# A change to a kernel

A Trainium2 kernel in Tile for eight cores. Each change is traced through the code before it is run; then its result is given, and at the end why.

## The inputs

From the reference program:

~~~python
D_MODEL = 1024
BATCH = 1
SEQ = 1024
DEPTH = 1
MEM_LEN = 256
DIFF_HEADS = 8
DIFF_HEAD_DIM = 64
DIFF_V_DIM = 2 * DIFF_HEAD_DIM
DIFF_QK_WIDTH = DIFF_HEADS * 2 * DIFF_HEAD_DIM
DIFF_WIDTH = DIFF_HEADS * DIFF_V_DIM
CONV_WIDTH = D_MODEL
CONV_K = 3
MEM_HEADS = 4
MEM_HEAD_DIM = 256
MEM_WIDTH = MEM_HEADS * MEM_HEAD_DIM
N_BRANCH = 3
D_FF = 4 * D_MODEL
Q_BLOCK = 128
NORM_EPS = 1e-6
MASK_VALUE = -1e30
SPLIT_SIZES = (DIFF_QK_WIDTH, DIFF_QK_WIDTH, DIFF_WIDTH, 3 * CONV_WIDTH, MEM_WIDTH, N_BRANCH * D_MODEL)
SPLIT_POINTS = tuple(int(v) for v in np.cumsum(SPLIT_SIZES)[:-1])
PROJ_WIDTH = int(sum(SPLIT_SIZES))
kernel_name = "hybrid_diffattn_shortconv_memxattn_block"
_drawn_inputs = setup_float32
def setup_float32(seed: int = 0) -> dict:
    key = jax.random.key(0)
    ks = jax.random.split(key, 26)
    f32 = jnp.float32
    L = DEPTH
    def nrm(k, shape, scale):
        return jax.random.normal(k, shape, f32) * scale
    def gain(k, shape):
        return 1.0 + 0.05 * jax.random.normal(k, shape, f32)
    return {
        'x': nrm(ks[0], (BATCH, SEQ, D_MODEL), 1.0),
        'mem': nrm(ks[1], (BATCH, MEM_LEN, D_MODEL), 1.0),
        'norm_mix_g': gain(ks[2], (L, D_MODEL)),
        'norm_mem_g': gain(ks[3], (L, D_MODEL)),
        'w_in': nrm(ks[4], (L, D_MODEL, PROJ_WIDTH), D_MODEL ** -0.5),
        'b_gate': nrm(ks[5], (L, N_BRANCH * D_MODEL), 0.1),
        'q_norm_g': gain(ks[6], (L, DIFF_HEAD_DIM)),
        'k_norm_g': gain(ks[7], (L, DIFF_HEAD_DIM)),
        'lam_q1': nrm(ks[8], (L, DIFF_HEAD_DIM), 0.1),
        'lam_k1': nrm(ks[9], (L, DIFF_HEAD_DIM), 0.1),
        'lam_q2': nrm(ks[10], (L, DIFF_HEAD_DIM), 0.1),
        'lam_k2': nrm(ks[11], (L, DIFF_HEAD_DIM), 0.1),
        'subln_g': gain(ks[12], (L, DIFF_V_DIM)),
        'w_attn_o': nrm(ks[13], (L, DIFF_WIDTH, D_MODEL), DIFF_WIDTH ** -0.5),
        'conv_w': nrm(ks[14], (L, CONV_K, CONV_WIDTH), CONV_K ** -0.5),
        'w_conv_o': nrm(ks[15], (L, CONV_WIDTH, D_MODEL), CONV_WIDTH ** -0.5),
        'w_mem_kv': nrm(ks[16], (L, D_MODEL, 2 * MEM_WIDTH), D_MODEL ** -0.5),
        'mq_norm_g': gain(ks[17], (L, MEM_HEAD_DIM)),
        'mk_norm_g': gain(ks[18], (L, MEM_HEAD_DIM)),
        'w_mem_o': nrm(ks[19], (L, MEM_WIDTH, D_MODEL), MEM_WIDTH ** -0.5),
        'w_o': nrm(ks[20], (L, D_MODEL, D_MODEL), D_MODEL ** -0.5),
        'norm_mlp_g': gain(ks[21], (L, D_MODEL)),
        'w_mlp_in': nrm(ks[22], (L, D_MODEL, D_FF), D_MODEL ** -0.5),
        'w_mlp_out': nrm(ks[23], (L, D_FF, D_MODEL), D_FF ** -0.5),
    }
def setup_float32(seed=0):
    import zlib
    import numpy as np
    out = dict(_drawn_inputs(seed))
    spreads = {}
    factors = {'norm_mem_g': 8.0,
     'k_norm_g': 2.818,
     'lam_k1': 24.24,
     'lam_q2': 8.0,
     'subln_g': 12.867,
     'mq_norm_g': 8.0,
     'mk_norm_g': 8.0,
     'norm_mlp_g': 3.69}
    for name, (base, spread) in spreads.items():
        noise = np.random.default_rng([zlib.crc32(name.encode()), seed]).standard_normal(out[name].shape)
        drawn = base * np.exp(spread * noise) if base else spread * noise
        out[name] = __import__('jax').numpy.asarray(drawn.astype(out[name].dtype))
    for name, factor in factors.items():
        out[name] = (out[name] * factor).astype(out[name].dtype)
    return out
def setup_inputs():
    return {k: jnp.asarray(v).astype(jnp.bfloat16) for k, v in setup_float32(0).items()}
~~~

## The kernel

This version passes the check below.

~~~python
from concourse import bass, mybir
import concourse.tile as tile
AF = mybir.ActivationFunctionType
ALU = mybir.AluOpType
X = mybir.AxisListType.X
BF = mybir.dt.bfloat16
F32 = mybir.dt.float32
HF = mybir.dt.float16
ALL = ("core_a", "core_b", "hbm")
EPS = 1e-6
def input_shard_spec():
    return {
        "x": (None, ALL, None),
        "conv_w": (None, None, ALL),
    }
def kernel(tc: tile.TileContext, ins: dict, outs: list) -> None:
    nc = tc.nc
    out = outs[0]
    pe, act, dve, pool, sp = nc.tensor, nc.scalar, nc.vector, nc.gpsimd, nc.sync
    pid_s = sp.partition_id()
    pid_p = pool.partition_id()
    from contextlib import ExitStack
    with ExitStack() as es:
        cst = es.enter_context(tc.sbuf_pool(name="cst", bufs=1))
        wbp = es.enter_context(tc.sbuf_pool(name="wbp", bufs=11))
        wrk = es.enter_context(tc.sbuf_pool(name="wrk", bufs=2))
        psS = es.enter_context(tc.psum_pool(name="psS", bufs=2))
        psM = es.enter_context(tc.psum_pool(name="psM", bufs=2))
        psT = es.enter_context(tc.psum_pool(name="psT", bufs=1))
        psO = es.enter_context(tc.psum_pool(name="psO", bufs=1))
        ET = mybir.EngineType
        hT = [cst.tile([128, 8, 4, 128], HF, name=f"hT{i}") for i in range(2)]
        cm = cst.tile([128, 2, 8, 128], HF, name="cm")
        cvA, mmA = cm[:, 0], cm[:, 1]
        atA = cst.tile([128, 8, 128], HF, name="atA")
        gzA = cst.tile([128, 8, 3, 128], HF, name="gzA")
        ces = es.enter_context(ExitStack())
        cc = ces.enter_context(
            tc.collective(
                replica_groups=[list(range(8))],
                shared_outs=[t[:] for t in (*hT, cm, atA, gzA)],
                sems=6,
            )
        )
        def gather(dst, src, sem):
            inc = cc.remote_dma_broadcast_einops(dst, src, remote_sem=sem, repeat="R p f -> S p R f")
            cc.wait_inc(sem, inc, acquire=[dst])
        def a2a(dst, src, sem):
            inc = cc.remote_dma_broadcast_einops(dst, src, remote_sem=sem, rearrange="R P S F -> S P R F")
            cc.wait_inc(sem, inc, acquire=[dst])
        def dep(a, b, why):
            tc.add_manual_dep(a.ins, b.ins.name, mybir.DependencyInfo(mybir.DependencyClass.Sync, mybir.DependencyReason.DATA), reason=why)
        xo = cst.tile([128, 1024], BF, name="xo")
        memx = wbp.tile([128, 2, 1024], BF, name="wb")
        sp.dma_start(out=memx[:], in_=ins["mem"][0].rearrange("(t p) d -> p t d", p=128))
        sp.dma_start(out=xo[:], in_=ins["x"][0])
        act.preload_act_table_set("natural_log_exp_and_others")
        prA = cst.tile([16, 128], BF, name="prA")
        act.dma_start(out=prA[0:8, :], in_=ins["norm_mix_g"][0].rearrange("(j p) -> j p", p=128))
        act.dma_start(out=prA[8:16, :], in_=ins["norm_mem_g"][0].rearrange("(j p) -> j p", p=128))
        NPR = 23
        prB = cst.tile([NPR, 128], BF, name="prB")
        act.dma_start(out=prB[17:19, :], in_=ins["mq_norm_g"][0].rearrange("(j p) -> j p", p=128))
        act.dma_start(out=prB[19:21, :], in_=ins["mk_norm_g"][0].rearrange("(j p) -> j p", p=128))
        for r, n in ((14, "q_norm_g"), (15, "k_norm_g")):
            act.dma_start(out=prB[r:r + 1, :].rearrange("o (c d) -> o c d", c=2), in_=ins[n][0:1, None, :].to_broadcast([1, 2, 64]))
        head = pid_s // 2
        win = ins["w_in"][0].rearrange("(k p) c -> p k c", p=128)
        wkv = ins["w_mem_kv"][0].rearrange("(k p) c -> p k c", p=128)
        w4 = [wbp.tile([128, 4096], BF, name="wb")]
        wm = wbp.tile([128, 2, 8, 256], BF, name="wb")
        wmk, wmv = wm[:, 0], wm[:, 1]
        w4 += [wbp.tile([128, 4096], BF, name="wb") for _ in range(2)]
        wt = {}
        def load_in(n, off, wd, ti, o, col):
            wt[n] = w4[ti][:, o * 1024:(o + wd) * 1024].rearrange("p (k c) -> p k c", k=8)
            return sp.dma_start(out=wt[n], in_=win[:, :, bass.ds(col + off, 128 * wd)])
        c1, c2, c3 = pid_s * 128, head * 256, pid_s * 384
        sp.dma_start(out=wmk, in_=wkv[:, :, bass.ds(head * 256, 256)])
        sp.dma_start(out=wmv, in_=wkv[:, :, bass.ds(head * 256 + 1024, 256)])
        load_in("k", 1024, 1, 0, 0, c1)
        early = [load_in("q", 0, 1, 0, 1, c1), load_in("v", 2048, 1, 0, 2, c1)]
        early += [load_in("xc", 3072, 1, 1, 0, c1), load_in("gc", 5120, 1, 1, 1, c1), load_in("qm", 6144, 2, 1, 2, c2)]
        early += [load_in("g", 7168, 3, 2, 0, c3), load_in("gb", 4096, 1, 2, 3, c1)]
        big = {}
        chain = list(early)
        todo = []
        for n in ("w_mem_o", "w_conv_o", "w_attn_o", "w_o"):
            for i in range(2):
                todo.append(((n, i), ins[n][0].rearrange("(k p) c -> p k c", p=128)[:, i * 4:i * 4 + 4]))
        for i in range(8):
            todo.append((("w1", i), ins["w_mlp_in"][0].rearrange("(k p) c -> p k c", p=128)[:, :, i * 512:i * 512 + 512]))
        for i in range(8):
            todo.append((("w2", i // 4, i % 4), ins["w_mlp_out"][0].rearrange("(k p) c -> p k c", p=128)[:, i % 4 * 8:i % 4 * 8 + 8, i // 4 * 512:i // 4 * 512 + 512]))
        def load_big(*tags, after=None):
            for tag in tags:
                key, src = todo.pop(0)
                t = cst.tile([128, 4096], BF, name=tag) if tag else wbp.tile([128, 4096], BF, name="wb")
                d = sp.dma_start(out=t[:], in_=src)
                dep(d, chain[-2], "few loads in flight")
                if after:
                    dep(d, after, "exchanges first")
                chain.append(d)
                big[key] = t
        onef = cst.tile([128, 128], F32, name="onef")
        dve.memset(onef[:], 1.0)
        ident = cst.tile([128, 128], BF, name="ident")
        pool.affine_select(out=ident[:], in_=onef[:], compare_op=ALU.is_equal, fill=0.0, base=0, pattern=[[-1, 128]], channel_multiplier=1)
        idh = cst.tile([128, 128], HF, name="idh")
        pool.affine_select(out=idh[:], in_=onef[:], compare_op=ALU.is_equal, fill=0.0, base=0, pattern=[[-1, 128]], channel_multiplier=1)
        for r, c, n in ((21, 0, "lam_q1"), (21, 1, "lam_q2"), (22, 0, "lam_k1"), (22, 1, "lam_k2")):
            pool.dma_start(out=prB[r:r + 1, c * 64:c * 64 + 64], in_=ins[n][0:1, :])
        pool.dma_start(out=prB[16:17, :], in_=ins["subln_g"][0].rearrange("(j p) -> j p", p=128))
        pool.dma_start(out=prB[11:14, :], in_=ins["conv_w"][0])
        pool.dma_start(out=prB[3:11, :], in_=ins["norm_mlp_g"][0].rearrange("(j p) -> j p", p=128))
        pool.dma_start(out=prB[0:3, :], in_=ins["b_gate"][0, bass.ds(pid_p * 384, 384)].rearrange("(b c) -> b c", b=3))
        mask = cst.tile([128, 128], BF, name="mask")
        dve.memset(mask[:], 0.0)
        pool.affine_select(out=mask[:], in_=mask[:], compare_op=ALU.is_ge, fill=-1e30, base=0, pattern=[[-1, 128]], channel_multiplier=1)
        o256 = cst.tile([128, 128], HF, name="o256")
        dve.memset(o256[:], 1.0 / 256)
        obd = cst.tile([128, 128], HF, name="obd")
        dve.memset(obd[:], 0.0)
        dve.memset(obd[0:64, 0:64], 1.0 / 64)
        dve.memset(obd[64:128, 64:128], 1.0 / 64)
        o128 = cst.tile([128, 128], HF, name="o128")
        dve.memset(o128[:], 1.0 / 128)
        epst = cst.tile([128, 1], F32, name="epst")
        dve.memset(epst[:], EPS)
        B4 = cst.tile([128, 4, 1024], HF, name="B")
        q0, q1, kn = B4[:, 0], B4[:, 1], B4[:, 2]
        v = B4[:, 3].rearrange("p (a b) -> p a b", a=8)
        pool.memset(q0[64:128, :], 0.0)
        pool.memset(q1[0:64, :], 0.0)
        def rsqrt(dst, src, scale=1.0, bias=None):
            act.activation(out=dst, in_=src, func=AF.Ln, scale=scale, bias=epst[:] if bias is None else bias)
            act.activation(out=dst, in_=dst, func=AF.Exp, scale=-0.5)
        ms = ces.enter_context(ExitStack())
        ms.enter_context(tc.manual_schedule(engines={ET.PE, ET.Activation, ET.DVE}))
        EF = [cst.tile([128, 4, 1024], HF, name=n) for n in "EF"]
        junk = EF[0][:, 0]
        ss = cst.tile([128, 4], F32, name="ss")
        rs = cst.tile([128, 4], F32, name="rs")
        dg = cst.tile([128, 3, 128], HF, name="dg")
        gA = cst.tile([128, 16], F32, name="gA")
        A4 = cst.tile([128, 4, 1024], HF, name="A")
        memT = A4[:, 0:2].rearrange("p a (b c) -> p (a b) c", b=4)
        qmT, sqm = A4[:, 2].rearrange("p (a b) -> p a b", a=2), A4[:, 3].rearrange("p (a b) -> p a b", a=2)
        pw = psM.tile([128, 128], F32, name="pm")
        def warm(n):
            for i in range(n):
                pe.matmul(pw[:], lhsT=o256[:], rhs=o256[:], start=True, stop=True)
        warm(34)
        dve.scalar_tensor_tensor(EF[0][:, 1], memx[:, 0], 1.0, memx[:, 0], ALU.mult, ALU.mult, accum_out=ss[:, 1:2])
        act.activation(out=junk, in_=memx[:, 1], func=AF.Square, accum_out=ss[:, 2:3])
        rsqrt(rs[:, 1:3], ss[:, 1:3], 1.0 / 1024)
        dve.scalar_tensor_tensor(EF[0][:, 2], xo[:], 1.0, xo[:], ALU.mult, ALU.mult, accum_out=ss[:, 0:1])
        rsqrt(rs[:, 0:1], ss[:, 0:1], 1.0 / 1024)
        pt = psM.tile([128, 16], BF, name="pm")
        pe.transpose(pt[:], prA[:], ident[0:16, 0:16])
        xT = cst.tile([128, 8, 128], BF, name="xT")
        px = psO.tile([128, 8, 128], BF, name="po")
        for k in range(8):
            pe.transpose(px[:, k], xo[:, k * 128:k * 128 + 128], ident[:])
        warm(10)
        for t in range(2):
            dve.tensor_scalar(dg[:, 1 + t], ident[:], rs[:, 1 + t:2 + t], None, ALU.mult)
        dve.tensor_scalar(dg[:, 0], ident[:], rs[:, 0:1], None, ALU.mult)
        dve.tensor_copy(gA[:], pt[:])
        dve.tensor_copy(xT[:], px[:])
        mp = []
        for kh in (1, 0):
            pt = psS.tile([128, 4, 256], F32, name="S")
            mp.insert(0, pt)
            for k in range(4):
                for t in range(2):
                    kk = kh * 4 + k
                    pe.matmul(pt[:, k, t * 128:t * 128 + 128], lhsT=memx[:, t, kk * 128:(kk + 1) * 128], rhs=dg[:, 1 + t], start=True, stop=True)
        hTo = cst.tile([128, 8, 128], HF, name="hTo")
        hp = []
        for hf in range(2):
            pt = (psM, psT)[hf].tile([128, 4, 128], F32, name=("pm", "pt")[hf])
            hp.append(pt)
            for j in range(4):
                k = hf * 4 + j
                pe.matmul(pt[:, j], lhsT=xo[:, k * 128:(k + 1) * 128], rhs=dg[:, 0], start=True, stop=True)
        warm(6)
        def own(hf):
            h = dve.tensor_tensor(hTo[:, hf * 4:hf * 4 + 4], hp[hf][:], gA[:, hf * 4:hf * 4 + 4, None].to_broadcast([128, 4, 128]), ALU.mult)
            gather(hT[hf].rearrange("p R k r -> p R (k r)"), hTo[:, hf * 4:hf * 4 + 4].rearrange("p k r -> p (k r)"), cc.sems[hf])
            return h
        own(0)
        for k in (0, 2):
            dve.tensor_tensor(memT[:, k:k + 2], mp[0][:, k:k + 2], gA[:, 8 + k:10 + k, None].to_broadcast([128, 2, 256]), ALU.mult)
        for k in range(4, 8):
            act.mul(memT[:, k], mp[k // 4][:, k % 4], gA[:, 8 + k:9 + k])
        hold = own(1)
        for i, d in enumerate(early):
            dep(d, hold if i < 3 else early[i - 3], "gather first")
        def hrows(k, h0, nR):
            return hT[k // 4][:, h0:h0 + nR, k % 4, :]
        kmT = cst.tile([128, 2, 256], HF, name="kmT")
        sq = wrk.tile([128, 2, 256], HF, name="sqk")
        pk = psO.tile([128, 2, 256], F32, name="po")
        for d in range(2):
            for i, k in enumerate((4, 5, 6, 7, 0, 1, 2, 3)):
                pe.matmul(pk[:, d], lhsT=wmk[:, k, d * 128:d * 128 + 128], rhs=memT[:, k], start=i == 0, stop=i == 7)
        act.activation(out=sq[:], in_=pk[:], func=AF.Square)
        vm = cst.tile([128, 2, 256], HF, name="vm")
        pv = psT.tile([128, 2, 256], F32, name="pt")
        for m in range(2):
            for k in range(8):
                pe.matmul(pv[:, m], lhsT=memT[:, k, m * 128:m * 128 + 128], rhs=wmv[:, k], start=k == 0, stop=k == 7)
        act.copy(vm[:], pv[:])
        gB = cst.tile([128, NPR], F32, name="gB")
        pt = psM.tile([128, NPR], BF, name="pm")
        pe.transpose(pt[:], prB[:], ident[0:NPR, 0:NPR])
        dve.tensor_copy(gB[:], pt[:])
        sm = cst.tile([128, 16], F32, name="sm")
        dve.scalar_tensor_tensor(sm[:, 0:1], gB[:, 14:15], 0.125, gB[:, 15:16], ALU.mult, ALU.mult)
        dve.scalar_tensor_tensor(sm[:, 1:3], gB[:, 17:19], 1.0 / 16, gB[:, 19:21], ALU.mult, ALU.mult)
        dve.tensor_scalar(sm[:, 3:4], gB[:, 16:17], 0.8, None, ALU.mult)
        lp = cst.tile([128, 2], F32, name="lp")
        dve.memset(lp[:], 0.0)
        dve.tensor_tensor(lp[0:64, 0:1], gB[0:64, 21:22], gB[0:64, 22:23], ALU.mult)
        dve.tensor_tensor(lp[64:128, 1:2], gB[64:128, 21:22], gB[64:128, 22:23], ALU.mult)
        pn = psM.tile([128, 256], F32, name="pm")
        for d in range(2):
            pe.matmul(pn[:], lhsT=o256[:], rhs=sq[:, d], start=d == 0, stop=d == 1)
        rk = wrk.tile([128, 256], F32, name="rk")
        rsqrt(rk[:], pn[:])
        for d in range(2):
            dve.scalar_tensor_tensor(kmT[:, d], pk[:, d], sm[:, 1 + d:2 + d], rk[:], ALU.mult, ALU.mult)
        ms.close()
        ms.enter_context(tc.manual_schedule(engines={ET.PE}))
        def proj(p, lhs, h, ks=range(8)):
            for k in ks:
                pe.matmul(p, lhsT=lhs[:, k], rhs=hrows(k, 4 * h, 4), start=k == 0, stop=k == 7)
        pK = psS.tile([128, 2, 512], F32, name="S")
        for kk in (range(0, 4), range(4, 8)):
            for h in range(2):
                proj(pK[:, h], wt["k"], h, kk)
        sk = [wrk.tile([128, 512], HF, name="sqk") for _ in range(2)]
        for h in range(2):
            act.activation(out=sk[h][:], in_=pK[:, h], func=AF.Square)
        pl = psM.tile([128, 2], F32, name="pm")
        pe.matmul(pl[:], lhsT=onef[:], rhs=lp[:], start=True, stop=True)
        act.activation(out=sm[:, 4:6], in_=pl[:], func=AF.Exp)
        dve.scalar_tensor_tensor(sm[:, 6:7], sm[:, 5:6], -0.2, sm[:, 4:5], ALU.add, ALU.subtract)
        nlam = sm[:, 6:7]
        pQ = psS.tile([128, 2, 512], F32, name="S")
        for h in range(2):
            proj(pQ[:, h], wt["q"], h)
        for h in range(2):
            p2 = psM.tile([128, 512], F32, name="pm")
            pe.matmul(p2[:], lhsT=obd[:], rhs=sk[h][:], start=True, stop=True)
            r = wrk.tile([128, 512], F32, name="rk")
            rsqrt(r[:], p2[:])
            dve.scalar_tensor_tensor(kn[:, h * 512:h * 512 + 512], pK[:, h], sm[:, 0:1], r[:], ALU.mult, ALU.mult)
        sk = [wrk.tile([128, 512], HF, name="sqk") for _ in range(2)]
        for h in range(2):
            act.activation(out=sk[h][:], in_=pQ[:, h], func=AF.Square)
        for h in range(2):
            p = (psO if h else psT).tile([128, 4, 128], F32, name="po" if h else "pt")
            for t in range(4):
                for k in range(8):
                    pe.matmul(p[:, t], lhsT=hT[k // 4][:, h * 4 + t, k % 4, :], rhs=wt["v"][:, k], start=k == 0, stop=k == 7)
            act.copy(v[:, h * 4:h * 4 + 4], p[:])
        for g in range(2):
            cs = slice(g * 512, g * 512 + 512)
            p2 = (psT, psM)[g].tile([128, 512], F32, name=("pt", "pm")[g])
            pe.matmul(p2[:], lhsT=obd[:], rhs=sk[g][:], start=True, stop=True)
            r = wrk.tile([128, 512], F32, name="rk")
            rsqrt(r[:], p2[:])
            dve.tensor_tensor(q0[0:64, cs], pQ[0:64, g], r[0:64, :], ALU.mult)
            dve.tensor_tensor(q1[64:128, cs], pQ[64:128, g], r[64:128, :], ALU.mult)
        ms.close()
        load_big(*[None] * 9)
        hTq = cst.tile([128, 8, 8, 64], HF, name="hTq")
        par = pid_p % 2
        for k in range(8):
            pool.tensor_copy(hTq[:, k], hT[k // 4][:, :, k % 4, bass.ds(par * 64, 64)])
        icv = cst.tile([128, 2050], HF, name="icv")
        inner, cv = icv[:, 0:1026], icv[:, 1026:2050]
        dve.memset(inner[:, 0:2], 0.0)
        G4 = cst.tile([128, 4096], HF, name="G")
        gzS = G4[:, 0:3072].rearrange("p (s b r) -> p s b r", s=8, b=3)
        pTm = G4[:, 3072:4096].rearrange("p (m q) -> p m q", m=2)
        cvS = cst.tile([128, 8, 128], HF, name="cvS")
        mmS = cst.tile([128, 8, 2, 64], HF, name="mmS")
        rqm = cst.tile([128, 4], F32, name="rqm")
        xsv = {}
        def f_xc(h):
            p = psM.tile([128, 512], F32, name="pm")
            proj(p[:], wt["xc"], h)
            xsv[h] = wrk.tile([128, 512], HF, name="xs")
            act.copy(xsv[h][:], p[:])
        def f_gc(h):
            p = psM.tile([128, 512], F32, name="pm")
            proj(p[:], wt["gc"], h)
            dve.tensor_tensor(inner[:, 2 + h * 512:514 + h * 512], p[:], xsv[h][:], ALU.mult)
            if h:
                tap = cst.tile([128, 2, 1024], F32, name="tap")
                pool.tensor_scalar(tap[:, 0], inner[:, 0:1024], gB[:, 11:12], None, ALU.mult)
                pool.tensor_scalar(tap[:, 1], inner[:, 1:1025], gB[:, 12:13], None, ALU.mult)
                pool.tensor_tensor(tap[:, 0], tap[:, 0], tap[:, 1], ALU.add)
                pool.tensor_scalar(tap[:, 1], inner[:, 2:1026], gB[:, 13:14], None, ALU.mult)
                pool.tensor_tensor(cv, tap[:, 0], tap[:, 1], ALU.add)
        def f_gb(h):
            p = psM.tile([128, 4, 128], F32, name="pm")
            proj(p.rearrange("p a b -> p (a b)"), wt["gb"], h)
            dve.tensor_tensor(cvS[:, h * 4:h * 4 + 4], p[:], cv[:, h * 512:h * 512 + 512].rearrange("p (a b) -> p a b", a=4), ALU.mult)
            if h:
                a2a(cvA, cvS[:], cc.sems[2])
        def f_g(br, h):
            p = psM.tile([128, 4, 128], F32, name="pm")
            proj(p.rearrange("p a b -> p (a b)"), wt["g"][:, :, br * 128:br * 128 + 128], h)
            act.activation(out=gzS[:, h * 4:h * 4 + 4, br], in_=p[:], func=AF.Identity, bias=gB[:, br:br + 1])
            if br == 2 and h:
                a2a(gzA.rearrange("p s b r -> p s (b r)"), gzS.rearrange("p s b r -> p s (b r)"), cc.sems[5])
        def f_qm(d):
            p = psM.tile([128, 512], F32, name="pm")
            for k in range(8):
                pe.matmul(p[:], lhsT=wt["qm"][:, k, d * 128:d * 128 + 128], rhs=hTq[:, k].rearrange("p a b -> p (a b)"), start=k == 0, stop=k == 7)
            act.activation(out=sqm[:, d], in_=p[:], func=AF.Square)
            dve.tensor_copy(qmT[:, d], p[:])
            if d:
                load_big(None, "hTq")
        pms = {}
        def f_mS(t2):
            if t2 == 0:
                pr = psM.tile([128, 4], F32, name="pm")
                for t in range(4):
                    for d in range(2):
                        pe.matmul(pr[:, t:t + 1], lhsT=sqm[:, d, t * 128:t * 128 + 128], rhs=o256[:, 0:1], start=d == 0, stop=d == 1)
                rsqrt(rqm[:], pr[:])
            S = psM.tile([128, 2, 256], F32, name="pm")
            nm = wrk.tile([128, 2], F32, name="nmm")
            ls = wrk.tile([128, 2], F32, name="lsm")
            for u in range(2):
                t = t2 * 2 + u
                for d in range(2):
                    pe.matmul(S[:, u], lhsT=qmT[:, d, t * 128:t * 128 + 128], rhs=kmT[:, d], start=d == 0, stop=d == 1)
            dve.tensor_reduce(nm[:], S[:], X, ALU.max, negate=True)
            dve.tensor_tensor(nm[:], nm[:], rqm[:, t2 * 2:t2 * 2 + 2], ALU.mult)
            pm = wrk.tile([128, 2, 256], HF, name="pmm")
            for u in range(2):
                t = t2 * 2 + u
                act.activation(out=pm[:, u], in_=S[:, u], func=AF.Exp, scale=rqm[:, t:t + 1], bias=nm[:, u:u + 1], accum_out=ls[:, u:u + 1])
            pms[t2] = pm, ls
        def f_mT(t2):
            pm, ls = pms[t2]
            dve.reciprocal(ls[:], ls[:])
            ptm = psT.tile([128, 2, 2, 128], HF, name="pt")
            for u in range(2):
                dve.tensor_scalar(pm[:, u], pm[:, u], ls[:, u:u + 1], None, ALU.mult)
                for m in range(2):
                    pe.transpose(ptm[:, m, u], pm[:, u, m * 128:m * 128 + 128], idh[:])
            act.copy(pTm[:, :, t2 * 256:t2 * 256 + 256], ptm.rearrange("p m u q -> p m (u q)"))
        def f_mO():
            for e in range(2):
                p = psM.tile([128, 512], F32, name="pm")
                for m in range(2):
                    pe.matmul(p[:], lhsT=vm[:, m, e * 128:e * 128 + 128], rhs=pTm[:, m], start=m == 0, stop=m == 1)
                act.copy(mmS[:, :, e, :], p.rearrange("p (s r) -> p s r", r=64))
            a2a(mmA, mmS.rearrange("p s e r -> p s (e r)"), cc.sems[3])
            load_big("tap", "A")
        F = [(f_xc, 0), (f_gc, 0), (f_xc, 1), (f_gc, 1), (f_qm, 0), (f_qm, 1), (f_g, 0, 0), (f_mS, 0), (f_g, 0, 1), (f_mS, 1), (f_g, 1, 0),
             (f_mT, 0), (f_g, 1, 1), (f_mT, 1), (f_g, 2, 0), (f_mO,), (f_g, 2, 1), (f_gb, 0), (f_gb, 1)]
        plan = {7: (1, 1), 6: (1, 1), 5: (1, 1), 4: (1, 2), 3: (1, 1), 2: (2, 1), 1: (1, 2), 0: (1, 1)}
        assert sum(a + b for a, b in plan.values()) == len(F)
        def fill(n):
            for _ in range(n):
                f, *a = F.pop(0)
                f(*a)
        atS = cst.tile([128, 8, 128], HF, name="atS")
        pos = {}
        def scores(t):
            n = (t + 1) * 128
            m = n - 128
            w = EF[t % 2]
            nm = wrk.tile([128, 2], F32, name="nm")
            ls = wrk.tile([128, 2], F32, name="ls")
            if t < 4:
                S2 = psS.tile([128, 2, 512], F32, name="S")
            for c, qt in enumerate((q0, q1)):
                S = S2[:, c] if t < 4 else psS.tile([128, 1024], F32, name="S")
                lh = qt[:, t * 128:t * 128 + 128]
                for c0 in range(0, m, 512):
                    e = min(m, c0 + 512)
                    pe.matmul(S[:, c0:e], lhsT=lh, rhs=kn[:, c0:e], start=True, stop=True)
                pe.matmul(S[:, m:n], lhsT=lh, rhs=kn[:, m:n], start=True, stop=False)
                pe.matmul(S[:, m:n], lhsT=ident[:], rhs=mask[:], start=False, stop=True)
                if t >= 4:
                    dve.tensor_reduce(nm[:, c:c + 1], S[:, 0:n], X, ALU.max, negate=True)
                    act.activation(out=w[:, c, 0:n], in_=S[:, 0:n], func=AF.Exp, bias=nm[:, c:c + 1], accum_out=ls[:, c:c + 1])
            if t < 4:
                dve.tensor_reduce(nm[:], S2[:, :, 0:n], X, ALU.max, negate=True)
                for c in range(2):
                    act.activation(out=w[:, c, 0:n], in_=S2[:, c, 0:n], func=AF.Exp, bias=nm[:, c:c + 1], accum_out=ls[:, c:c + 1])
            return ls
        def combine(t, ls):
            n = (t + 1) * 128
            w = EF[t % 2]
            dve.reciprocal(ls[:], ls[:])
            dve.tensor_scalar(w[:, 0, 0:n], w[:, 0, 0:n], ls[:, 0:1], None, ALU.mult)
            dve.tensor_scalar(w[:, 1, 0:n], w[:, 1, 0:n], ls[:, 1:2], nlam, ALU.mult, ALU.mult)
            dve.tensor_tensor(w[:, 2, 0:n], w[:, 0, 0:n], w[:, 1, 0:n], ALU.add)
        def flip(t):
            w = EF[t % 2]
            pt = psT.tile([128, 8, 128], HF, name="pt")
            for b in range(t + 1):
                pe.transpose(pt[:, b], w[:, 2, b * 128:b * 128 + 128], idh[:])
            aT = w[:, 3].rearrange("p (a b) -> p a b", a=8)
            if t % 2 == 0:
                act.copy(aT[:, 0:t + 1], pt[:, 0:t + 1])
            else:
                dve.tensor_copy(aT[:, 0:t + 1], pt[:, 0:t + 1])
        def av(t):
            aT = EF[t % 2][:, 3].rearrange("p (a b) -> p a b", a=8)
            if t % 4 == 3:
                pos[t // 4] = psO.tile([128, 4, 128], F32, name="po")
            po = pos[t // 4]
            for b in range(t + 1):
                pe.matmul(po[:, t % 4], lhsT=v[:, b], rhs=aT[:, b], start=b == 0, stop=b == t)
        def subln_sq(t):
            so = wrk.tile([128, 512], HF, name="sqk")
            act.activation(out=so[:], in_=pos[t // 4].rearrange("p a b -> p (a b)"), func=AF.Square)
            return so
        def subln(t, so):
            p2 = psM.tile([128, 512], F32, name="pm")
            pe.matmul(p2[:], lhsT=o128[:], rhs=so[:], start=True, stop=True)
            r = wrk.tile([128, 512], F32, name="rk")
            rsqrt(r[:], p2[:])
            return dve.scalar_tensor_tensor(atS[:, t:t + 4].rearrange("p a b -> p (a b)"), pos[t // 4].rearrange("p a b -> p (a b)"), sm[:, 3:4], r[:], ALU.mult, ALU.mult)
        mmv = mmA.rearrange("p (h b) (e r) -> p h e b r", b=2, e=2)
        def oproj(p, n, src, js):
            for i, j in enumerate(js):
                for k in range(8):
                    w = big[n, k // 4].rearrange("p (k c) -> p k c", k=4)
                    pe.matmul(p[:, i], lhsT=w[:, k % 4, j * 128:j * 128 + 128], rhs=src(k), start=k == 0, stop=k == 7)
        mem_src, conv_src, attn_src = (lambda k: mmv[:, k // 2, k % 2]), (lambda k: cvA[:, k]), (lambda k: atA[:, k])
        so = None
        for t in range(7, -1, -1):
            ls = scores(t)
            fill(plan[t][0])
            if t < 7:
                flip(t + 1)
            fill(plan[t][1])
            if so:
                subln(4, so)
                so = None
            if t < 7:
                av(t + 1)
            if t == 3:
                so = subln_sq(4)
            combine(t, ls)
        ms.enter_context(tc.manual_schedule(engines={ET.PE}))
        flip(0)
        pMm = psS.tile([128, 8, 128], F32, name="S")
        pCv = psS.tile([128, 8, 128], F32, name="S")
        oproj(pMm[:, 0:1], "w_mem_o", mem_src, range(0, 1))
        av(0)
        so = subln_sq(0)
        oproj(pMm[:, 1:4], "w_mem_o", mem_src, range(1, 4))
        last_at = subln(0, so)
        oproj(pMm[:, 4:8], "w_mem_o", mem_src, range(4, 8))
        ms.close()
        a2a(atA[:], atS[:], cc.sems[4])
        load_big(None, None, "hT0", "hT1", "B", "E", "F", after=last_at)
        gate = gzA.rearrange("p s b r -> p (s b) r").rearrange("p (b k) r -> p b k r", b=3)
        for br in (2, 1, 0):
            act.activation(out=gate[:, br], in_=gate[:, br], func=AF.Sigmoid)
        oproj(pCv, "w_conv_o", conv_src, range(8))
        xgT = cst.tile([128, 8, 128], BF, name="hTo")
        gm = gB[:, 3:11]
        dve.tensor_tensor(xgT[:], xT[:], gm[:, :, None].to_broadcast([128, 8, 128]), ALU.mult)
        load_big(None, None)
        mg = cst.tile([128, 8, 128], BF, name="mg")
        dve.tensor_tensor(mg[:], pMm[:], gate[:, 2], ALU.mult)
        tmp = cst.tile([128, 8, 128], BF, name="mmS")
        dve.tensor_tensor(tmp[:], pCv[:], gate[:, 1], ALU.mult)
        dve.tensor_tensor(mg[:], mg[:], tmp[:], ALU.add)
        banks = [(psM, "pm"), (psM, "pm"), (psO, "po"), (psT, "pt")]
        for g in range(4):
            p = banks[g][0].tile([128, 2, 128], F32, name=banks[g][1])
            oproj(p, "w_attn_o", attn_src, (g * 2, g * 2 + 1))
            tmp = wrk.tile([128, 2, 128], BF, name="xs")
            dve.tensor_tensor(tmp[:], p[:], gate[:, 0, g * 2:g * 2 + 2], ALU.mult)
            dve.tensor_tensor(mg[:, g * 2:g * 2 + 2], mg[:, g * 2:g * 2 + 2], tmp[:], ALU.add)
        load_big(None, None)
        x2, x2g, sx, x2r = (cst.tile([128, 8, 128], BF, name=n) for n in ("cvS", "atS", "mmS", "icv"))
        for g in range(4):
            p = banks[g][0].tile([128, 2, 128], F32, name=banks[g][1])
            oproj(p, "w_o", lambda k: mg[:, k], (g * 2, g * 2 + 1))
            for u in range(2):
                j = g * 2 + u
                dve.scalar_tensor_tensor(x2g[:, j], p[:, u], gm[:, j:j + 1], xgT[:, j], ALU.mult, ALU.add)
            dve.tensor_tensor(x2[:, g * 2:g * 2 + 2], p[:], xT[:, g * 2:g * 2 + 2], ALU.add)
        hid = cst.tile([128, 32, 128], BF, name="G")
        for i in range(8):
            w = big["w1", i].rearrange("p (k c) -> p k c", k=8)
            p = psM.tile([128, 4, 128], F32, name="pm")
            for j in range(4):
                for k in range(8):
                    pe.matmul(p[:, j], lhsT=w[:, k, j * 128:j * 128 + 128], rhs=x2g[:, k], start=k == 0, stop=k == 7)
            rl = wrk.tile([128, 4, 128], BF, name="xs")
            act.activation(out=rl[:], in_=p[:], func=AF.Relu)
            dve.tensor_tensor(hid[:, i * 4:i * 4 + 4], rl[:], rl[:], ALU.mult)
            if i == 1:
                act.activation(out=sx[:], in_=x2[:], func=AF.Square)
                pt = psT.tile([128, 8, 128], BF, name="pt")
                for k in range(8):
                    pe.transpose(pt[:, k], x2[:, k], ident[:])
                act.copy(x2r[:], pt[:])
            if i == 2:
                pq = psO.tile([128, 1], F32, name="po")
                for k in range(8):
                    pe.matmul(pq[:], lhsT=sx[:, k], rhs=o256[:, 0:1], start=k == 0, stop=k == 7)
                r2 = cst.tile([128, 1], F32, name="r2")
                dve.tensor_scalar(r2[:], pq[:], 0.25, EPS, ALU.mult, ALU.add)
                dve.reciprocal(r2[:], r2[:])
        x2f = x2r.rearrange("p k c -> p (k c)")
        assert not todo
        oX, oY = cst.tile([128, 2, 8, 256], BF, name="hTq"), cst.tile([128, 2, 8, 256], BF, name="tap")
        outA = [oX[:, 0], oX[:, 1], oY[:, 1, :, 0:128], oY[:, 0], oY[:, 1, :, 128:256]]
        ces.close()
        cc = es.enter_context(
            tc.collective(replica_groups=[list(range(8))], shared_outs=[oX[:], oY[:]], sems=5, stream="fin"))
        orow = cst.tile([128, 1024], BF, name="mg")
        ov = out[0].rearrange("(r p) c -> p r c", p=128)
        for i, (c0, c1) in enumerate(((0, 256), (256, 512), (512, 640), (640, 896), (896, 1024))):
            nh = c0 // 512
            p = psM.tile([128, 512], F32, name="pm")
            for k in range(32):
                w = big["w2", nh, k // 8].rearrange("p (k c) -> p k c", k=8)
                pe.matmul(p[:, 0:c1 - c0], lhsT=hid[:, k], rhs=w[:, k % 8, c0 - nh * 512:c1 - nh * 512], start=k == 0, stop=k == 31)
            dve.scalar_tensor_tensor(orow[:, c0:c1], p[:, 0:c1 - c0], r2[:], x2f[:, c0:c1], ALU.mult, ALU.add)
            gather(outA[i], orow[:, c0:c1], cc.sems[i])
            sp.dma_start(out=ov[:, :, c0:c1], in_=outA[i])
~~~

## The check

Each version is built for the chip and then run in the instruction-level simulator with its race detector on. The run must end, and the outputs must be finite and agree with the reference within bounds. A version can fail by a data race, a semaphore race, a deadlock, NaN or inf, wrong values, a read of memory that it has not written, or a refusal by the build. The simulator fills memory that was never written with NaN and refuses most reads of bytes that still belong to an earlier tile. Tile gives a tile its slot at its first write; tiles of one tag take their slots in the order in which the code first writes them, while other ready work may be reordered; a deadlock over slots is found when the kernel is built.

## Change 1, to the kernel above

~~~diff
--- before.py
+++ after.py
@@ -12,6 +12,7 @@
     return {
         "x": (None, ALL, None),
         "conv_w": (None, None, ALL),
+        "mem": (None, "hbm", None),
     }
 def kernel(tc: tile.TileContext, ins: dict, outs: list) -> None:
     nc = tc.nc
@@ -29,7 +30,8 @@
         psT = es.enter_context(tc.psum_pool(name="psT", bufs=1))
         psO = es.enter_context(tc.psum_pool(name="psO", bufs=1))
         ET = mybir.EngineType
-        hT = [cst.tile([128, 8, 4, 128], HF, name=f"hT{i}") for i in range(2)]
+        hT = [cst.tile([128, 2, 8, 2, 128], HF, name=f"hT{i}") for i in range(2)]
+        kvA = cst.tile([128, 8, 512], HF, name="G")
         cm = cst.tile([128, 2, 8, 128], HF, name="cm")
         cvA, mmA = cm[:, 0], cm[:, 1]
         atA = cst.tile([128, 8, 128], HF, name="atA")
@@ -38,8 +40,8 @@
         cc = ces.enter_context(
             tc.collective(
                 replica_groups=[list(range(8))],
-                shared_outs=[t[:] for t in (*hT, cm, atA, gzA)],
-                sems=6,
+                shared_outs=[t[:] for t in (*hT, kvA, cm, atA, gzA)],
+                sems=9,
             )
         )
         def gather(dst, src, sem):
@@ -51,9 +53,9 @@
         def dep(a, b, why):
             tc.add_manual_dep(a.ins, b.ins.name, mybir.DependencyInfo(mybir.DependencyClass.Sync, mybir.DependencyReason.DATA), reason=why)
         xo = cst.tile([128, 1024], BF, name="xo")
-        memx = wbp.tile([128, 2, 1024], BF, name="wb")
-        sp.dma_start(out=memx[:], in_=ins["mem"][0].rearrange("(t p) d -> p t d", p=128))
+        memx = wbp.tile([128, 1024], BF, name="wb")
         sp.dma_start(out=xo[:], in_=ins["x"][0])
+        sp.dma_start(out=memx[:], in_=ins["mem"][0])
         act.preload_act_table_set("natural_log_exp_and_others")
         prA = cst.tile([16, 128], BF, name="prA")
         act.dma_start(out=prA[0:8, :], in_=ins["norm_mix_g"][0].rearrange("(j p) -> j p", p=128))
@@ -76,10 +78,10 @@
             wt[n] = w4[ti][:, o * 1024:(o + wd) * 1024].rearrange("p (k c) -> p k c", k=8)
             return sp.dma_start(out=wt[n], in_=win[:, :, bass.ds(col + off, 128 * wd)])
         c1, c2, c3 = pid_s * 128, head * 256, pid_s * 384
+        load_in("k", 1024, 1, 0, 0, c1)
         sp.dma_start(out=wmk, in_=wkv[:, :, bass.ds(head * 256, 256)])
-        sp.dma_start(out=wmv, in_=wkv[:, :, bass.ds(head * 256 + 1024, 256)])
-        load_in("k", 1024, 1, 0, 0, c1)
         early = [load_in("q", 0, 1, 0, 1, c1), load_in("v", 2048, 1, 0, 2, c1)]
+        early.append(sp.dma_start(out=wmv, in_=wkv[:, :, bass.ds(head * 256 + 1024, 256)]))
         early += [load_in("xc", 3072, 1, 1, 0, c1), load_in("gc", 5120, 1, 1, 1, c1), load_in("qm", 6144, 2, 1, 2, c2)]
         early += [load_in("g", 7168, 3, 2, 0, c3), load_in("gb", 4096, 1, 2, 3, c1)]
         big = {}
@@ -117,13 +119,13 @@
         mask = cst.tile([128, 128], BF, name="mask")
         dve.memset(mask[:], 0.0)
         pool.affine_select(out=mask[:], in_=mask[:], compare_op=ALU.is_ge, fill=-1e30, base=0, pattern=[[-1, 128]], channel_multiplier=1)
-        o256 = cst.tile([128, 128], HF, name="o256")
+        o256 = cst.tile([128, 128], BF, name="o256")
         dve.memset(o256[:], 1.0 / 256)
-        obd = cst.tile([128, 128], HF, name="obd")
+        obd = cst.tile([128, 128], BF, name="obd")
         dve.memset(obd[:], 0.0)
         dve.memset(obd[0:64, 0:64], 1.0 / 64)
         dve.memset(obd[64:128, 64:128], 1.0 / 64)
-        o128 = cst.tile([128, 128], HF, name="o128")
+        o128 = cst.tile([128, 128], BF, name="o128")
         dve.memset(o128[:], 1.0 / 128)
         epst = cst.tile([128, 1], F32, name="epst")
         dve.memset(epst[:], EPS)
@@ -144,18 +146,19 @@
         dg = cst.tile([128, 3, 128], HF, name="dg")
         gA = cst.tile([128, 16], F32, name="gA")
         A4 = cst.tile([128, 4, 1024], HF, name="A")
-        memT = A4[:, 0:2].rearrange("p a (b c) -> p (a b) c", b=4)
-        qmT, sqm = A4[:, 2].rearrange("p (a b) -> p a b", a=2), A4[:, 3].rearrange("p (a b) -> p a b", a=2)
+        memT = A4[:, 0].rearrange("p (b c) -> p b c", b=8)
+        qmT, sqm = A4[:, 2].rearrange("p (a b) -> p a b", a=2), A4[:, 3].bitcast(BF).rearrange("p (a b) -> p a b", a=2)
         pw = psM.tile([128, 128], F32, name="pm")
         def warm(n):
             for i in range(n):
                 pe.matmul(pw[:], lhsT=o256[:], rhs=o256[:], start=True, stop=True)
-        warm(34)
-        dve.scalar_tensor_tensor(EF[0][:, 1], memx[:, 0], 1.0, memx[:, 0], ALU.mult, ALU.mult, accum_out=ss[:, 1:2])
-        act.activation(out=junk, in_=memx[:, 1], func=AF.Square, accum_out=ss[:, 2:3])
-        rsqrt(rs[:, 1:3], ss[:, 1:3], 1.0 / 1024)
-        dve.scalar_tensor_tensor(EF[0][:, 2], xo[:], 1.0, xo[:], ALU.mult, ALU.mult, accum_out=ss[:, 0:1])
-        rsqrt(rs[:, 0:1], ss[:, 0:1], 1.0 / 1024)
+        warm(24)
+        dve.scalar_tensor_tensor(EF[0][:, 1, 0:512], xo[:, 0:512], 1.0, xo[:, 0:512], ALU.mult, ALU.mult, accum_out=ss[:, 0:1])
+        act.activation(out=junk[:, 0:512], in_=xo[:, 512:1024], func=AF.Square, accum_out=ss[:, 1:2])
+        dve.tensor_scalar(ss[:, 2:3], ss[:, 0:1], 1.0 / 1024, EPS, ALU.mult, ALU.add)
+        rsqrt(rs[:, 0:1], ss[:, 1:2], 1.0 / 1024, ss[:, 2:3])
+        act.activation(out=junk, in_=memx[:], func=AF.Square, accum_out=ss[:, 3:4])
+        rsqrt(rs[:, 1:2], ss[:, 3:4], 1.0 / 1024)
         pt = psM.tile([128, 16], BF, name="pm")
         pe.transpose(pt[:], prA[:], ident[0:16, 0:16])
         xT = cst.tile([128, 8, 128], BF, name="xT")
@@ -163,19 +166,8 @@
         for k in range(8):
             pe.transpose(px[:, k], xo[:, k * 128:k * 128 + 128], ident[:])
         warm(10)
-        for t in range(2):
-            dve.tensor_scalar(dg[:, 1 + t], ident[:], rs[:, 1 + t:2 + t], None, ALU.mult)
+        dve.tensor_copy(gA[:], pt[:])
         dve.tensor_scalar(dg[:, 0], ident[:], rs[:, 0:1], None, ALU.mult)
-        dve.tensor_copy(gA[:], pt[:])
-        dve.tensor_copy(xT[:], px[:])
-        mp = []
-        for kh in (1, 0):
-            pt = psS.tile([128, 4, 256], F32, name="S")
-            mp.insert(0, pt)
-            for k in range(4):
-                for t in range(2):
-                    kk = kh * 4 + k
-                    pe.matmul(pt[:, k, t * 128:t * 128 + 128], lhsT=memx[:, t, kk * 128:(kk + 1) * 128], rhs=dg[:, 1 + t], start=True, stop=True)
         hTo = cst.tile([128, 8, 128], HF, name="hTo")
         hp = []
         for hf in range(2):
@@ -185,35 +177,34 @@
                 k = hf * 4 + j
                 pe.matmul(pt[:, j], lhsT=xo[:, k * 128:(k + 1) * 128], rhs=dg[:, 0], start=True, stop=True)
         warm(6)
-        def own(hf):
-            h = dve.tensor_tensor(hTo[:, hf * 4:hf * 4 + 4], hp[hf][:], gA[:, hf * 4:hf * 4 + 4, None].to_broadcast([128, 4, 128]), ALU.mult)
-            gather(hT[hf].rearrange("p R k r -> p R (k r)"), hTo[:, hf * 4:hf * 4 + 4].rearrange("p k r -> p (k r)"), cc.sems[hf])
+        mp = psS.tile([128, 8, 128], F32, name="S")
+        for k in range(8):
+            pe.matmul(mp[:, k], lhsT=memx[:, k * 128:(k + 1) * 128], rhs=dg[:, 1], start=True, stop=True)
+        warm(6)
+        def own(c):
+            h = dve.tensor_tensor(hTo[:, c * 2:c * 2 + 2], hp[c // 2][:, c % 2 * 2:c % 2 * 2 + 2], gA[:, c * 2:c * 2 + 2, None].to_broadcast([128, 2, 128]), ALU.mult)
+            gather(hT[c // 2][:, c % 2].rearrange("p R k r -> p R (k r)"), hTo[:, c * 2:c * 2 + 2].rearrange("p k r -> p (k r)"), cc.sems[(0, 1, 6, 7)[c]])
             return h
-        own(0)
-        for k in (0, 2):
-            dve.tensor_tensor(memT[:, k:k + 2], mp[0][:, k:k + 2], gA[:, 8 + k:10 + k, None].to_broadcast([128, 2, 256]), ALU.mult)
+        holds = [own(0), own(1)]
+        dve.tensor_scalar(dg[:, 1], ident[:], rs[:, 1:2], None, ALU.mult)
+        holds += [own(2), own(3)]
+        dve.tensor_tensor(memT[:, 0:4], mp[:, 0:4], gA[:, 8:12, None].to_broadcast([128, 4, 128]), ALU.mult)
         for k in range(4, 8):
-            act.mul(memT[:, k], mp[k // 4][:, k % 4], gA[:, 8 + k:9 + k])
-        hold = own(1)
+            act.mul(memT[:, k], mp[:, k], gA[:, 8 + k:9 + k])
+        dve.tensor_copy(xT[:], px[:])
         for i, d in enumerate(early):
-            dep(d, hold if i < 3 else early[i - 3], "gather first")
+            dep(d, holds[0] if i == 0 else holds[3] if i < 3 else early[i - 3], "gather first")
         def hrows(k, h0, nR):
-            return hT[k // 4][:, h0:h0 + nR, k % 4, :]
-        kmT = cst.tile([128, 2, 256], HF, name="kmT")
-        sq = wrk.tile([128, 2, 256], HF, name="sqk")
-        pk = psO.tile([128, 2, 256], F32, name="po")
+            return hT[k // 4][:, k // 2 % 2, h0:h0 + nR, k % 2, :]
+        kvS = cst.tile([128, 512], HF, name="kvS")
+        sq = wrk.tile([128, 2, 128], BF, name="sqk")
+        pk = psM.tile([128, 2, 128], F32, name="pm")
         for d in range(2):
             for i, k in enumerate((4, 5, 6, 7, 0, 1, 2, 3)):
                 pe.matmul(pk[:, d], lhsT=wmk[:, k, d * 128:d * 128 + 128], rhs=memT[:, k], start=i == 0, stop=i == 7)
         act.activation(out=sq[:], in_=pk[:], func=AF.Square)
-        vm = cst.tile([128, 2, 256], HF, name="vm")
-        pv = psT.tile([128, 2, 256], F32, name="pt")
-        for m in range(2):
-            for k in range(8):
-                pe.matmul(pv[:, m], lhsT=memT[:, k, m * 128:m * 128 + 128], rhs=wmv[:, k], start=k == 0, stop=k == 7)
-        act.copy(vm[:], pv[:])
         gB = cst.tile([128, NPR], F32, name="gB")
-        pt = psM.tile([128, NPR], BF, name="pm")
+        pt = psO.tile([128, NPR], BF, name="po")
         pe.transpose(pt[:], prB[:], ident[0:NPR, 0:NPR])
         dve.tensor_copy(gB[:], pt[:])
         sm = cst.tile([128, 16], F32, name="sm")
@@ -224,48 +215,50 @@
         dve.memset(lp[:], 0.0)
         dve.tensor_tensor(lp[0:64, 0:1], gB[0:64, 21:22], gB[0:64, 22:23], ALU.mult)
         dve.tensor_tensor(lp[64:128, 1:2], gB[64:128, 21:22], gB[64:128, 22:23], ALU.mult)
-        pn = psM.tile([128, 256], F32, name="pm")
+        pK = psS.tile([128, 2, 512], F32, name="S")
+        pQ = psS.tile([128, 2, 512], F32, name="S")
+        def qk(c, ns):
+            for p, n in ns:
+                for h in range(2):
+                    for k in (c * 2, c * 2 + 1):
+                        pe.matmul(p[:, h], lhsT=wt[n][:, k], rhs=hrows(k, 4 * h, 4), start=k == 0, stop=k == 7)
+        qk(0, ((pK, "k"),))
+        pn = psM.tile([128, 128], F32, name="pm")
         for d in range(2):
             pe.matmul(pn[:], lhsT=o256[:], rhs=sq[:, d], start=d == 0, stop=d == 1)
-        rk = wrk.tile([128, 256], F32, name="rk")
+        rk = wrk.tile([128, 128], F32, name="rk")
         rsqrt(rk[:], pn[:])
         for d in range(2):
-            dve.scalar_tensor_tensor(kmT[:, d], pk[:, d], sm[:, 1 + d:2 + d], rk[:], ALU.mult, ALU.mult)
+            dve.scalar_tensor_tensor(kvS[:, d * 128:d * 128 + 128], pk[:, d], sm[:, 1 + d:2 + d], rk[:], ALU.mult, ALU.mult)
         ms.close()
         ms.enter_context(tc.manual_schedule(engines={ET.PE}))
         def proj(p, lhs, h, ks=range(8)):
             for k in ks:
                 pe.matmul(p, lhsT=lhs[:, k], rhs=hrows(k, 4 * h, 4), start=k == 0, stop=k == 7)
-        pK = psS.tile([128, 2, 512], F32, name="S")
-        for kk in (range(0, 4), range(4, 8)):
+        qk(0, ((pQ, "q"),))
+        for c in range(1, 4):
+            qk(c, ((pK, "k"), (pQ, "q")))
+        def squares(p):
+            sk = [wrk.tile([128, 512], BF, name="sqk") for _ in range(2)]
             for h in range(2):
-                proj(pK[:, h], wt["k"], h, kk)
-        sk = [wrk.tile([128, 512], HF, name="sqk") for _ in range(2)]
-        for h in range(2):
-            act.activation(out=sk[h][:], in_=pK[:, h], func=AF.Square)
-        pl = psM.tile([128, 2], F32, name="pm")
-        pe.matmul(pl[:], lhsT=onef[:], rhs=lp[:], start=True, stop=True)
-        act.activation(out=sm[:, 4:6], in_=pl[:], func=AF.Exp)
-        dve.scalar_tensor_tensor(sm[:, 6:7], sm[:, 5:6], -0.2, sm[:, 4:5], ALU.add, ALU.subtract)
-        nlam = sm[:, 6:7]
-        pQ = psS.tile([128, 2, 512], F32, name="S")
-        for h in range(2):
-            proj(pQ[:, h], wt["q"], h)
+                act.activation(out=sk[h][:], in_=p[:, h], func=AF.Square)
+            return sk
+        def vproj(h):
+            p = (psO if h else psT).tile([128, 4, 128], F32, name="po" if h else "pt")
+            for t in range(4):
+                for k in range(8):
+                    pe.matmul(p[:, t], lhsT=hrows(k, h * 4 + t, 1).rearrange("p a r -> p (a r)"), rhs=wt["v"][:, k], start=k == 0, stop=k == 7)
+            act.copy(v[:, h * 4:h * 4 + 4], p[:])
+        sk = squares(pK)
+        vproj(0)
         for h in range(2):
             p2 = psM.tile([128, 512], F32, name="pm")
             pe.matmul(p2[:], lhsT=obd[:], rhs=sk[h][:], start=True, stop=True)
             r = wrk.tile([128, 512], F32, name="rk")
             rsqrt(r[:], p2[:])
             dve.scalar_tensor_tensor(kn[:, h * 512:h * 512 + 512], pK[:, h], sm[:, 0:1], r[:], ALU.mult, ALU.mult)
-        sk = [wrk.tile([128, 512], HF, name="sqk") for _ in range(2)]
-        for h in range(2):
-            act.activation(out=sk[h][:], in_=pQ[:, h], func=AF.Square)
-        for h in range(2):
-            p = (psO if h else psT).tile([128, 4, 128], F32, name="po" if h else "pt")
-            for t in range(4):
-                for k in range(8):
-                    pe.matmul(p[:, t], lhsT=hT[k // 4][:, h * 4 + t, k % 4, :], rhs=wt["v"][:, k], start=k == 0, stop=k == 7)
-            act.copy(v[:, h * 4:h * 4 + 4], p[:])
+        sk = squares(pQ)
+        vproj(1)
         for g in range(2):
             cs = slice(g * 512, g * 512 + 512)
             p2 = (psT, psM)[g].tile([128, 512], F32, name=("pt", "pm")[g])
@@ -274,12 +267,27 @@
             rsqrt(r[:], p2[:])
             dve.tensor_tensor(q0[0:64, cs], pQ[0:64, g], r[0:64, :], ALU.mult)
             dve.tensor_tensor(q1[64:128, cs], pQ[64:128, g], r[64:128, :], ALU.mult)
+        pv = psM.tile([128, 256], F32, name="pm")
+        for k in range(8):
+            pe.matmul(pv[:], lhsT=memT[:, k], rhs=wmv[:, k], start=k == 0, stop=k == 7)
+        dve.tensor_copy(kvS[:, 256:512], pv[:])
+        gather(kvA[:], kvS[:], cc.sems[8])
+        pl = psM.tile([128, 2], F32, name="pm")
+        pe.matmul(pl[:], lhsT=onef[:], rhs=lp[:], start=True, stop=True)
+        act.activation(out=sm[:, 4:6], in_=pl[:], func=AF.Exp)
+        dve.scalar_tensor_tensor(sm[:, 6:7], sm[:, 5:6], -0.2, sm[:, 4:5], ALU.add, ALU.subtract)
+        nlam = sm[:, 6:7]
         ms.close()
         load_big(*[None] * 9)
         hTq = cst.tile([128, 8, 8, 64], HF, name="hTq")
         par = pid_p % 2
         for k in range(8):
-            pool.tensor_copy(hTq[:, k], hT[k // 4][:, :, k % 4, bass.ds(par * 64, 64)])
+            pool.tensor_copy(hTq[:, k], hT[k // 4][:, k // 2 % 2, :, k % 2, bass.ds(par * 64, 64)])
+        kmT = cst.tile([128, 2, 256], HF, name="kmT")
+        vm = cst.tile([128, 2, 256], HF, name="vm")
+        pair = kvA[:, bass.ds(pid_p // 2 * 2, 2)]
+        pool.tensor_copy(kmT.rearrange("p d (a m) -> p a d m", a=2), pair[:, :, 0:256].rearrange("p a (d m) -> p a d m", d=2))
+        pool.tensor_copy(vm[:], pair[:, :, 256:512])
         icv = cst.tile([128, 2050], HF, name="icv")
         inner, cv = icv[:, 0:1026], icv[:, 1026:2050]
         dve.memset(inner[:, 0:2], 0.0)
@@ -424,7 +432,7 @@
             for b in range(t + 1):
                 pe.matmul(po[:, t % 4], lhsT=v[:, b], rhs=aT[:, b], start=b == 0, stop=b == t)
         def subln_sq(t):
-            so = wrk.tile([128, 512], HF, name="sqk")
+            so = wrk.tile([128, 512], BF, name="sqk")
             act.activation(out=so[:], in_=pos[t // 4].rearrange("p a b -> p (a b)"), func=AF.Square)
             return so
         def subln(t, so):
~~~

### Trace

1. The hunks in order.
- Spec: `mem` is sharded over "hbm", so each core holds 128 of the 256 memory rows.
- `hT[i]` becomes [128, 2, 8, 2, 128]. `kvA` is new, [128, 8, 512] HF, under tag "G". The collective gains `kvA`, and `sems` goes from 6 to 9.
- `memx` becomes [128, 1024] and is loaded after `xo`. The `wmv` load moves into `early`.
- `o256`, `obd` and `o128` become BF; `sqm` is a BF bitcast.
- Statistics: `xo` is squared in halves into `ss[:, 0:2]`, and `memx` into `ss[:, 3:4]`. `rs` columns are now 0 and 1.
- `dg`: the loop over t that wrote `dg[:, 1 + t]` is gone. `mp` is one psS tile, and a new `dg[:, 1]` line stands after `own(1)`.
- Four gathers use sems 0, 1, 6 and 7; `holds` replaces `hold`.
- `kvS` replaces the local `kmT` and `vm`. `pk` moves to psM and the `gB` transpose to psO.
- `qk` interleaves `pK` and `pQ`. `squares` and `vproj` are reordered, and `pv` and `pl` come last.
- `kvA` is gathered on sem 8, and Pool copies `kmT` and `vm` out of a pair of its rows.
- `so` becomes BF.

2. `mem` shape. `ins["mem"][0]` is now [128, 1024], which fits `memx` [128, 1024]. If "hbm" selects the parity of the core, cores 2j and 2j+1 hold rows 0–127 and 128–255. `head = pid_s // 2` is equal on both, so their halves belong to one head. The order of the mesh axes is not printed, but "hbm" stands last in `ALL`.

3. Statistics. `ss[:, 0:1]` is the first half's sum. `ss[:, 2:3]` becomes ss0/1024 + EPS. Ln then takes ss1/1024 plus that bias, which is the full mean square plus EPS. The bias is a [128, 1] SBUF operand, which ACTIVATE accepts. For `memx`, all 1024 columns go to `ss[:, 3:4]`, and `rs[:, 1:2]` follows with `epst`. Each column is written before it is read.

4. `dg`. Which lines write it, and in what order? The text after the change, in program order, reads:
- `dve.tensor_copy(gA[:], pt[:])`
- `dve.tensor_scalar(dg[:, 0], ident[:], rs[:, 0:1], None, ALU.mult)`
- the `hp` matmuls with `rhs=dg[:, 0]`
- `warm(6)`
- `mp`, with `pe.matmul(mp[:, k], lhsT=memx[:, k * 128:(k + 1) * 128], rhs=dg[:, 1], start=True, stop=True)` for k = 0 to 7
- `warm(6)`, then the definition of `own`
- `holds = [own(0), own(1)]`
- `dve.tensor_scalar(dg[:, 1], ident[:], rs[:, 1:2], None, ALU.mult)`

For k = 0 the rhs is `dg[:, 1]`, bytes 256–511 of each partition of the tile. The only earlier write to `dg` covers bytes 0–255. The old writer, `dg[:, 1 + t]`, was removed above. The trips k = 3 and k = 7 read the same 256 bytes.

5. Can the scheduler put the later write first? Tile derives dependencies from the order in which the accesses are traced. The matmul is traced as a reader of `dg[:, 1]` before any writer, so it gets no read-after-write edge. The later `tensor_scalar` becomes a write after a read and must wait for the eight matmuls. This span also stands inside `manual_schedule(engines={ET.PE, ET.Activation, ET.DVE})`. On every schedule, then, PE reads first and DVE writes afterwards.

6. Do those bytes hold anything? `dg` is the only tile named "dg" in `cst`, with bufs=1, so no earlier tile of its tag filled them. The tile has its slot from the write of `dg[:, 0]`, so the build has an address for the read. The simulator fills such bytes with NaN. The read is therefore one of never-written memory, and its product would make `mp`, then `memT`, `pk` and `kvS` NaN.

7. Remaining places: psM, with two slots. `pw` holds one and the `prA` transpose the other; the latter frees after the `gA` copy, which DVE runs before `dg[:, 0]`. `hp[0]` takes it. `pw` ends with the last `warm(6)`, so a slot is free for `pk`. `pn` needs `hp[0]` freed by `own(0)` and `own(1)`, which DVE issues earlier. No cycle appears.

8. psS, psO and psT. `mp` and `pK` fill the two psS slots. `pQ` is first written after `mp` is read by the `memT` instructions, which precede it. In psO, the `gB` transpose waits for `dve.tensor_copy(xT[:], px[:])`, and that copy stands before the `gB` copy on DVE. `hp[1]` in psT is freed by `own(3)` before `vproj(0)`.

9. Accumulation in `qk`. `pK[:, 0]` and `pK[:, 1]` are each 512 fp32, one 2 KiB bank apiece, and `pQ` occupies two other banks. Chunk c = 0 issues k = 0 with start and then k = 1; c = 3 ends with k = 7 and stop. By the PSUM page of the Trainium skill, a first matmul clears bits over its own bank and quadrants, so interleaving across four separate banks harms no group. In `pk`, d = 0 completes before d = 1 starts in the shared bank, so the later clearing does not touch an open sum.

10. hT indexing. `own(c)` writes `hT[c // 2][:, c % 2]`, blocks 2c and 2c+1. `hrows` reads `hT[k // 4][:, k // 2 % 2, ..., k % 2, :]`. For k = 5 that is hT[1], chunk 0, block 1, which is c = 2; for k = 0 it is hT[0], chunk 0, block 0. The `hTq` copies use the same indices. Sems 0, 1, 6, 7 and 8 do not coincide with 2, 3, 4 and 5, so no increment of one exchange can meet another's wait.

11. `kvA`. Each row holds 256 `kvS` columns of keys, (d m), and 256 of values. Pool reads rows 2j and 2j+1 after `cc.wait_inc(sem, inc, acquire=[dst])`, all in SBUF, which Pool may access. `G4` under the same tag is first written by `f_g`, and its slot waits for the Pool copies. Both tiles are 8192 bytes per partition, so the tag does not grow.

12. Forecast. The layout, bank, slot and semaphore changes hold up. The certain fault is the `rhs=dg[:, 1]` read traced before its only writer, met early on every core and on every schedule. The first failure should be reported as a read of memory never written. A report of it as NaN on the way is the nearest alternative, since the fill is NaN.

Verdict before the run: it reads memory that it has not written, or goes out of bounds (chance of passing: 3 in 100).

### Result

The version read memory that it had not written, or went out of bounds.

~~~text
concourse.bass_interp.WorkerFailure: Worker process crashed during simulation: 1 (exit code 1), 2 (exit code 1), 3 (exit code 1), 4 (exit code 1), 5 (exit code 1), 6 (exit code 1), 7 (exit code 1), 8 (exit code 1)
Worker 1 raised RuntimeError: Attempt to read data for sbuf tensor dg_193 (id: 33) accessed memory that's uninitialized
(The other workers' errors are in this exception's `raised`, and on stderr.)
~~~

## Trying a fix

Steps 4 to 6 found this fault: Worker 1 reports `dg_193` (id: 33) uninitialized, the tile `dg` whose columns `dg[:, 1]` the `mp` matmuls read before their writer. Moving those matmuls behind that writer supplies the missing order and keeps `own(0)` and `own(1)` first on DVE.

~~~diff
--- before.py
+++ after.py
@@ -178,8 +178,4 @@
                 pe.matmul(pt[:, j], lhsT=xo[:, k * 128:(k + 1) * 128], rhs=dg[:, 0], start=True, stop=True)
         warm(6)
-        mp = psS.tile([128, 8, 128], F32, name="S")
-        for k in range(8):
-            pe.matmul(mp[:, k], lhsT=memx[:, k * 128:(k + 1) * 128], rhs=dg[:, 1], start=True, stop=True)
-        warm(6)
         def own(c):
             h = dve.tensor_tensor(hTo[:, c * 2:c * 2 + 2], hp[c // 2][:, c % 2 * 2:c % 2 * 2 + 2], gA[:, c * 2:c * 2 + 2, None].to_broadcast([128, 2, 128]), ALU.mult)
@@ -188,4 +184,8 @@
         holds = [own(0), own(1)]
         dve.tensor_scalar(dg[:, 1], ident[:], rs[:, 1:2], None, ALU.mult)
+        mp = psS.tile([128, 8, 128], F32, name="S")
+        for k in range(8):
+            pe.matmul(mp[:, k], lhsT=memx[:, k * 128:(k + 1) * 128], rhs=dg[:, 1], start=True, stop=True)
+        warm(6)
         holds += [own(2), own(3)]
         dve.tensor_tensor(memT[:, 0:4], mp[:, 0:4], gA[:, 8:12, None].to_broadcast([128, 4, 128]), ALU.mult)
~~~

The matmuls become traced readers after the write of `dg[:, 1]`, so PE waits for DVE. That write needs only `rs[:, 1:2]`, and `own(0)` and `own(1)` need only `hp[0]`, so no cycle arises. PE's own order and the slot counts stay as they were. The crash may have hidden a fault in the `kvA` exchange, its reuse of tag "G" or the BF squares; none shows in the code, so passing is likely. Chance of passing: 86 in 100.

The patched version passed the check.

The pass confirms that the read now follows its writer; the patched version was not run on a chip. The patch cures the fault. Writing `dg[:, 1]` right after `dg[:, 0]` would also do. The forecast's "need only `hp[0]`" is false, since `own` also reads `gA`, and the write also reads `ident`.

## Why change 1 failed

Tile orders accesses as the code traces them, so a write traced after a read can only wait for it. Before the change, `dve.tensor_scalar(dg[:, 1 + t], ident[:], rs[:, 1 + t:2 + t], None, ALU.mult)` stood ahead of the memory matmuls and filled the slices that they read.

A chip would be harmed too (not run): by the code, the whole of `dg[:, 1]`, which should be a diagonal matrix of reciprocal norms, would be whatever SBUF held, so the gathered keys and values would be wrong.

The trace in hindsight. The forecast was right, and by the real cause. Steps 4, 5 and 6 decide the case and hold; the message agrees with them, though it prints neither the instruction nor the order. The failing run reached the simulator, so its build had found no deadlock over the slots of steps 7 and 8, but it left the run-time claims of steps 9 to 11 untested; the patched version keeps those hunks and passed, which tests them together and none alone. Step 2 rested on a guess about the mesh axis order, which it declared.

To carry over. When a change deletes a block that fills slices of a shared tile and adds a replacement elsewhere, check that the replacement stands in the code before the first reader of each slice, since Tile takes its dependencies from that order.
